# A change to a kernel

A Trainium2 kernel in raw Bass for eight cores. Each change is traced through the code before it is run; then its result is given, and at the end why.

## The inputs

From the reference program:

~~~python
D_MODEL = 1024
BATCH = 8
SEQ = 2048
DEPTH = 4
N_META = 16
MIX_W = D_MODEL
ATT_W = MIX_W // 2
REC_W = MIX_W - ATT_W
ATT_HEAD_DIM = 64
N_ATT_HEADS = ATT_W // ATT_HEAD_DIM
N_REC_BLOCKS = 8
REC_BLOCK = REC_W // N_REC_BLOCKS
CONV_WIDTH = 4
RG_C = 8.0
D_FF = 4 * D_MODEL
Q_BLOCK = 128
NORM_EPS = 1e-6
D_IN = 3 * ATT_W + N_ATT_HEADS + 2 * REC_W
def setup_inputs(seed: int = 0) -> dict:
    key = jax.random.key(seed)
    ks = jax.random.split(key, 24)
    f32 = jnp.float32
    L = DEPTH
    nrm = lambda k, shape, s: (jax.random.normal(k, shape, f32) * s)
    x = jax.random.normal(ks[0], (BATCH, SEQ, D_MODEL), f32)
    meta = nrm(ks[1], (N_META, D_MODEL), 1.0)
    attn_norm_g = 1.0 + nrm(ks[2], (L, D_MODEL), 0.02)
    w_in = nrm(ks[3], (L, D_MODEL, D_IN), D_MODEL ** -0.5)
    b_f = jax.random.uniform(ks[4], (L, N_ATT_HEADS), f32, 1.0, 5.0)
    conv_w = nrm(ks[5], (L, CONV_WIDTH, REC_W), CONV_WIDTH ** -0.5)
    conv_b = nrm(ks[6], (L, REC_W), 0.02)
    w_gate_a = nrm(ks[7], (L, N_REC_BLOCKS, REC_BLOCK, REC_BLOCK), REC_BLOCK ** -0.5)
    b_gate_a = nrm(ks[8], (L, REC_W), 0.02)
    w_gate_x = nrm(ks[9], (L, N_REC_BLOCKS, REC_BLOCK, REC_BLOCK), REC_BLOCK ** -0.5)
    b_gate_x = nrm(ks[10], (L, REC_W), 0.02)
    u = jax.random.uniform(ks[11], (L, REC_W), f32, 0.9, 0.999)
    a_base = u ** (1.0 / RG_C)
    lru_L = jnp.log(a_base) - jnp.log1p(-a_base)
    attn_out_g = 1.0 + nrm(ks[12], (L, ATT_W), 0.02)
    rec_out_g = 1.0 + nrm(ks[13], (L, REC_W), 0.02)
    w_out = nrm(ks[14], (L, MIX_W, D_MODEL), (MIX_W * 2 * DEPTH) ** -0.5)
    mlp_norm_g = 1.0 + nrm(ks[15], (L, D_MODEL), 0.02)
    w_up = nrm(ks[16], (L, D_MODEL, D_FF), D_MODEL ** -0.5)
    w_down = nrm(ks[17], (L, D_FF, D_MODEL), (D_FF * 2 * DEPTH) ** -0.5)
    final_g = 1.0 + nrm(ks[18], (D_MODEL,), 0.02)
    return {"x": x, "meta": meta, "attn_norm_g": attn_norm_g, "w_in": w_in,
            "b_f": b_f, "conv_w": conv_w, "conv_b": conv_b,
            "w_gate_a": w_gate_a, "b_gate_a": b_gate_a,
            "w_gate_x": w_gate_x, "b_gate_x": b_gate_x, "lru_L": lru_L,
            "attn_out_g": attn_out_g, "rec_out_g": rec_out_g, "w_out": w_out,
            "mlp_norm_g": mlp_norm_g, "w_up": w_up, "w_down": w_down,
            "final_g": final_g}
~~~

## The kernel

This version passes the check below. Parts that the changes do not touch are left out, as marked.

~~~python
import numpy as np
import concourse.bass as bass
import concourse.mybir as mybir
from concourse.bass_utils import run_bass_kernel_spmd
F32 = mybir.dt.float32
BF16 = mybir.dt.bfloat16
AF = mybir.ActivationFunctionType
ALU = mybir.AluOpType
DEPTH = 4
T = 2064
S = 2048
D = 1024
# ... lines 13 to 17 left out
TT = [(0, 512), (512, 512), (1024, 512), (1536, 384), (1920, 144)]
BACK = (4, 3, 2, 1, 0)
KT = [(128 * i, 128) for i in range(16)] + [(2048, 16)]
NWB = 6
WCOLS = 256
LAST = DEPTH - 1
class Count:
    def __init__(self, nc, name, keys, step=1):
        self.sem = nc.alloc_semaphore(name)
        self.step = step
        self.at = {}
# ... lines 29 to 33 left out
    def up(self, key):
        self.done += self.step
        assert self.at[key] == self.done, (key, self.at[key], self.done)
        return self.sem, self.step
# ... lines 38 to 44 left out
    def wait_ge(self, sem, val):
        if self.had.get(sem.name, 0) < val:
            self.had[sem.name] = val
            self.e.wait_ge(sem, val)
QK_ITEMS = [(w, u, mm, ti) for w in "qk" for u in range(2) for mm in range(2) for ti in range(5)]
def front_fill():
    items = [("f", ti) for ti in range(5)] + [("qk",) + k for k in QK_ITEMS]
# ... lines 52 to 54 left out
FILLS = [it for part in FILL for it in part]
# ... lines 56 to 122 left out
            for c in range(4):
                yield ("mr", n - 1, c)
# ... lines 125 to 145 stand in the diff
    if k0 < t0:
        return 0, 0
    return k0 - t0, nk
# ... lines 149 to 169 left out
WBASE = {"xr": 1544, "yr": 2056, "q": 0, "k": 512, "v": 1024}
# ... lines 171 to 174 left out
def build():
    nc = bass.Bass("TRN2", target_bir_lowering=False)
    nl = DEPTH
    hin = nc.dram_tensor("hin", [T, D], F32, kind="ExternalInput").ap()
    w_in = nc.dram_tensor("w_in", [nl, D, DIN], F32, kind="ExternalInput").ap()
    w_out = nc.dram_tensor("w_out", [nl, D, D], F32, kind="ExternalInput").ap()
    w_up = nc.dram_tensor("w_up", [nl, D, DFF], F32, kind="ExternalInput").ap()
    w_dn = nc.dram_tensor("w_dn", [nl, DFF, D], F32, kind="ExternalInput").ap()
# ... lines 183 to 189 left out
    def sb(name, shape, dt):
        return nc.alloc_sbuf_tensor(name, shape, dt).ap()
    HQ = sb("HQ", [128, 8 * T], F32)
    H = [HQ[:, 8 * t0:8 * (t0 + n)].rearrange("p (c t) -> p c t", t=n) for t0, n in TT]
    Q = [HQ[:, 8 * t0:8 * t0 + 4 * n].bitcast(BF16).rearrange("p (h t) -> p h t", t=n) for t0, n in TT]
    K = [HQ[:, 8 * t0 + 4 * n:8 * t0 + 8 * n].bitcast(BF16).rearrange("p (h t) -> p h t", t=n) for t0, n in TT]
    ZT = sb("ZT", [128, 8, T], BF16)
    HID = sb("HID", [128, 8, T], BF16)
    HIDf = HID.rearrange("p c t -> p (c t)")
    MR = sb("MR", [128, 4, T], BF16)
    WBA = sb("WBA", [128, NWB, 8, WCOLS], BF16)
    WB = [WBA[:, i] for i in range(NWB)]
    ones_bf = sb("ones_bf", [128, 128], BF16)
    mones_bf = sb("mones_bf", [128, 128], BF16)
    neg_bf = sb("neg_bf", [128, 128], BF16)
    id_f = sb("id_f", [128, 128], F32)
    id_bf = sb("id_bf", [128, 128], BF16)
    EPSB = sb("EPSB", [128, 1], F32)
    QRT = sb("QRT", [128, 1], F32)
    PPt = [sb("PP%d" % i, [128, NPP], F32) for i in range(2)]
    GA = [sb("GA%d" % i, [128, 4, 128], BF16) for i in range(2)]
    GX = [sb("GX%d" % i, [128, 4, 128], BF16) for i in range(2)]
# ... lines 212 to 218 stand in the diff
    PSA = nc.alloc_psum_tensor("ps", [128, 8, 512], F32).ap()
    PS = [PSA[:, i] for i in range(8)]
    off = [0]
    def take(shape, dtype):
        n = int(np.prod(shape[1:]))
        nb = (n * (4 if dtype == F32 else 2) + 31) // 32 * 32
        assert off[0] + nb <= arena_bytes, (off[0], nb, arena_bytes)
        a = ARENA[:, off[0] // 4:(off[0] + nb) // 4]
        off[0] += nb
        if dtype != F32:
            a = a.bitcast(dtype)
        a = a[:, 0:n]
        return a.rearrange("p (a b) -> p a b", b=shape[2]) if len(shape) == 3 else a
    STL = [take([128, 1024], F32) for _ in range(2)]
    off[0] = 0
    RX = take([128, 4, 515], F32)
    RC = take([128, 4, 512], F32)
    RCB = take([128, 4, 512], BF16)
# ... lines 237 to 247 stand in the diff
    FRS = take([128, 512], F32)
    MRf = MR.rearrange("p c t -> p (c t)").bitcast(F32)
    STO = [MRf[:, 1024 * i:1024 * i + 1024] for i in range(2)]
# ... lines 251 to 256 stand in the diff
    FP = [FPa[:, k] for k in range(3)]
    V = HIDf[:, 0:17 * 768].rearrange("p (i c) -> p i c", c=768)
    Vh = HIDf[:, 0:17 * 768].rearrange("p (i a b d) -> p i a b d", a=4, b=3, d=64)
    C = lambda name, keys, step=1: Count(nc, name, keys, step)
    layers = range(nl)
# ... lines 262 to 266 left out
    HRE = [C("s_hre%d" % j, layers, 16) for j in range(5)]
# ... lines 268 to 275 left out
    norms = []
    norms += [(0, 0, j) for j in range(5)]
    for l in layers:
        norms += [(l, 1, j) for j in BACK]
# ... lines 280 to 288 stand in the diff
    qk = QK_ITEMS
    KQP = C("s_qk_pe", [(l,) + k for l in layers for k in qk])
# ... lines 291 to 297 left out
    KFA = C("s_f_act", [(l, ti) for l in layers for ti in range(6)])
    KFD = C("s_f_dve", [(l, k) for l in layers for k in ("c", "p0", "d0", "p1", "d1", "p2")])
# ... lines 300 to 307 stand in the diff
    om = [(ti, m) for ti in BACK for m in range(8)]
# ... lines 309 to 314 stand in the diff
    KUD = C("s_up_dve", [(l,) + k for l in layers for k in ups])
    UPS = list(UPI)
    dns = [(l, g) + k for l in layers for g in range(4) for k in down_order(l, g)]
    DNI = {k: i for i, k in enumerate(dns)}
# ... lines 319 to 327 left out
        t0, n = TT[ti]
# ... lines 329 to 342 left out
    def weights(eng, l, name, g, u):
        j = UIDX[l, name, g, u]
        eng.wait_ge(*WL[WSLOT[j]][j])
        return WB[WSLOT[j]]
    def hready(eng, l, which, kc, t0, n):
# ... lines 348 to 353 left out
        elif which == 1:
            eng.wait_ge(*KPD[l, win_of(t0), kc])
        else:
# ... lines 357 to 362 stand in the diff
    def blocks_upto(ti):
        return blocks_of(ti)[-1][0]
    def pool():
        e = Once(nc.gpsimd)
        k = 0
        for a, v in ((ones_bf, 1.0), (mones_bf, -1.0), (EPSB, EPS), (QRT, 0.25), (neg_bf, -131072.0), (id_f, 1.0), (id_bf, 1.0),
# ... lines 369 to 377 left out
        def load_units(upto):
            while issued[0] < min(len(UNITS), upto):
# ... lines 380 to 383 left out
                if name == "o":
                    src = w_out[l, :, u * WCOLS:(u + 1) * WCOLS]
                elif name == "up":
                    src = w_up[l, :, g * 1024 + u * WCOLS:g * 1024 + (u + 1) * WCOLS]
                elif name == "dn":
                    src = w_dn[l, g * 1024:(g + 1) * 1024, u * WCOLS:(u + 1) * WCOLS]
                else:
                    src = w_in[l, :, WBASE[name] + u * WCOLS:WBASE[name] + (u + 1) * WCOLS]
# ... lines 392 to 422 left out
    def sp():
        e = Once(nc.sync)
        def load_params(l):
            i = l % 2
            if l >= 2:
                e.wait_ge(*KRD[l - 2, "mr", 4, 3])
                e.wait_ge(*KFA[l - 2, 4])
                e.wait_ge(*KND[l - 2, 0])
# ... lines 431 to 440 left out
        def gate_rows(l):
# ... lines 442 to 450 left out
            for j, (t0, n) in enumerate(TT):
                e.wait_ge(*HSP[j][l])
                e.wait_ge(*ND[(l, 0, j), 7])
                nc.sync.dma_start(out=Q[j][64:70], in_=fq[:, :, t0:t0 + n]).then_inc(sem, 16)
                nc.sync.dma_start(out=K[j][64:70], in_=fk[:, :, t0:t0 + n]).then_inc(sem, 16)
        def reload(l):
# ... lines 457 to 463 stand in the diff
            if i >= 2:
                e.wait_ge(*LT[i - 2, 1])
# ... lines 466 to 468 left out
        for dst, src in ((fq[3:6], ones_bf), (fk[0:3], mones_bf)):
            rows = dst.rearrange("k h t -> (k h t)").rearrange("(r c) -> r c", c=128)
            for r0, nr in ((0, 128), (128, 128), (256, 128), (384, 3)):
                nc.sync.dma_start(out=rows[r0:r0 + nr], in_=src[0:nr, :]).then_inc(sem, 16)
        for l in layers:
# ... lines 474 to 476 left out
            if l + 1 < nl:
                e.wait_ge(*KPD[l, 0, 7])
                load_params(l + 1)
        for b, (t0, n) in enumerate(KT):
# ... lines 481 to 488 left out
    def pe():
        e = Once(nc.tensor)
        mm_ = nc.tensor.matmul
        e.wait_ge(*CONST.all)
        def norm(m):
            l, which, j = m
            n = TT[j][1]
            ps = PS[norm_bank(m)]
            if which == 0 and l > 0 and j < 2:
# ... lines 498 to 511 stand in the diff
            e.wait_ge(*HIN[i % 2][i])
            for g in range(2):
                ps3 = PS[(2 * i + g) % 4].rearrange("p (a b) -> p a b", b=128)
                if i >= 2 and g == 0:
                    e.wait_ge(*LA_[i - 2])
                elif i >= 2:
# ... lines 518 to 522 left out
            for j in range(5):
                if i == blocks_upto(j):
                    norm((0, 0, j))
        for l in layers:
            par = l % 2
            def xy(step, n, c):
                t0, N = TT[n]
                k = XY.index((step, n, c))
# ... lines 531 to 537 stand in the diff
                    e.wait_ge(*KRA[(l, "x") + XY[k - 2][1:]])
                else:
                    e.wait_ge(*KRA[(l, "gelu") + XY[k - 2][1:]])
                for kc in range(8):
                    x = mm_(PS[4 + k % 2][:, 0:N], lhsT=w[:, kc, (c % 2) * 128:(c % 2) * 128 + 128], rhs=ZT[:, kc, t0:t0 + N],
                            start=(kc == 0), stop=(kc == 7))
                x.then_inc(*KRP.up((l, step, n, c)))
            def gate(n, c):
# ... lines 546 to 558 left out
                else:
                    e.wait_ge(*KUA[UPS[160 * l - 1]])
                    e.wait_ge(*NA[(l, 0, 4), 8])
                mm_(PS[b][:, 0:N], lhsT=GA[par][:, c, :], rhs=RCB[:, c, 0:N], start=True, stop=True)
                mm_(PS[b + 1][:, 0:N], lhsT=GX[par][:, c, :], rhs=RCB[:, c, 0:N], start=True, stop=True).then_inc(
# ... lines 564 to 571 left out
            def fill(it):
                k = FILLS.index(it)
                ps = PS[6 + k % 2]
# ... lines 575 to 582 left out
                if it[0] == "f":
# ... lines 584 to 586 left out
                    x.then_inc(*KFP.up((l, it[1])))
                else:
                    _, w_, u, mm, ti = it
                    w = weights(e, l, w_, 0, u)
                    for kc in range(8):
                        x = mm_(ps[:, 0:n], lhsT=w[:, kc, mm * 128:mm * 128 + 128], rhs=ZT[:, kc, t0:t0 + n],
                                start=(kc == 0), stop=(kc == 7))
# ... lines 594 to 599 stand in the diff
                xy("xr", 1, c)
            for n in range(5):
# ... lines 602 to 618 left out
            for i, (t0, nk) in enumerate(KT):
                weights(e, l, "v", 0, 0)
                weights(e, l, "v", 0, 1)
                ps = PS[4 + i % 4]
# ... lines 623 to 637 left out
            e.wait_ge(*KRA[l, "n1", 4])
            e.wait_ge(*FQK[l])
# ... lines 640 to 701 stand in the diff
                        continue
                    t0, n = TT[ti]
# ... lines 704 to 711 stand in the diff
                        x = mm_(PS[k % 4][:, 0:n], lhsT=w[:, kc, mm * 128:mm * 128 + 128], rhs=ZT[:, kc, t0:t0 + n],
                                start=(kc == 0), stop=(kc == 7))
                    x.then_inc(*KUP.up((l, g, u, mm, ti)))
                for (u, mm, ti) in down_order(l, g):
# ... lines 716 to 719 left out
                    if k - 160 * l < 4:
                        e.wait_ge(*NA[(l, 1, 0), 8])
                    else:
                        e.wait_ge(*KDD[dns[k - 4]])
                    for kc in range(8):
# ... lines 725 to 735 stand in the diff
            e.wait_ge(*KSA[ti, kc])
            if ti > 0 and kc == 0:
                e.wait_ge(*KSA[ti - 1, 8])
            elif kc == 0:
                e.wait_ge(*KUA[UPS[-1]])
            nc.tensor.matmul(PS[3][:, 0:n], lhsT=ones_bf, rhs=FSQ[(8 * ti + kc) % 3][:, 0:n], start=(kc == 0), stop=(kc == 7)).then_inc(
                *KSS.up((ti, kc)))
        for b, tb, nb in blocks_of(ti):
            for g in range(2):
                q = 2 * b + g
                p3 = PS[q % 3].rearrange("p (a b) -> p a b", b=128)
                e.wait_ge(*KSY[b])
                if q >= 3:
                    if (q - 3) % 2 == 0:
                        e.wait_ge(*KS0[(q - 3) // 2])
                    else:
                        e.wait_ge(*KS1[(q - 3) // 2])
                for j in range(4):
                    x = nc.tensor.transpose(p3[0:nb, j, :], FY[b % 2][:, 4 * g + j, 0:nb], id_f)
                x.then_inc(*KST.up((b, g)))
    def act():
        e = Once(nc.scalar)
        act_ = nc.scalar.activation
        e.wait_ge(*CONST.all)
        def norm(m):
# ... lines 761 to 773 stand in the diff
            e.wait_ge(*NA[m, 8])
            act_(out=NRS[:, 0:n], in_=NRS[:, 0:n], func=AF.Exp, scale=-0.5).then_inc(*NA.up((m, 9)))
        for i, (t0, n) in enumerate(KT):
            ps3 = PS[(2 * i) % 4].rearrange("p (a b) -> p a b", b=128)
            e.wait_ge(*LT[i, 0])
            w = win_of(t0)
            act_(out=H[w][:, 0:4, t0 - TT[w][0]:t0 - TT[w][0] + n], in_=ps3[:, :, 0:n], func=AF.Copy).then_inc(*LA_.up(i))
# ... lines 781 to 783 left out
        for l in layers:
            par = l % 2
            PP = PPt[par]
# ... lines 787 to 789 left out
            act_(out=SM[:, 16:20], in_=PP[:, 28:32], func=AF.Exp, scale=-1.0).then_inc(*KRA.up((l, "sp1")))
            e.wait_ge(*KRA[l, "sp1"])
            act_(out=SM[:, 16:20], in_=SM[:, 16:20], func=AF.Ln, bias=1.0).then_inc(*KRA.up((l, "sp2")))
# ... lines 793 to 802 left out
            def evict(it):
                t0, n = TT[it[-1]]
                ps = PS[6 + FILLS.index(it) % 2]
# ... lines 806 to 815 left out
                else:
                    _, w_, u, mm, ti = it
# ... lines 818 to 820 left out
                    dst = Q[ti] if w_ == "q" else K[ti]
# ... lines 822 to 850 left out
            for n in range(5):
# ... lines 852 to 871 left out
                act_(out=RM[:, :, 0:N], in_=RA[:, :, 0:N], func=AF.Square).then_inc(*KRA.up((l, "aa", n)))
                evict(FILL[n + 1][1])
                e.wait_ge(*KRA[l, "aa", n])
                act_(out=RM[:, :, 0:N], in_=RM[:, :, 0:N], func=AF.Ln, bias=QRT, scale=-0.25).then_inc(*KRA.up((l, "ln", n)))
                evict(FILL[n + 1][2])
                e.wait_ge(*KRA[l, "ln", n])
                act_(out=RM[:, :, 0:N], in_=RM[:, :, 0:N], func=AF.Exp, scale=0.5).then_inc(*KRA.up((l, "mult", n)))
# ... lines 879 to 892 left out
            for i, (t0, nk) in enumerate(KT):
                if i % 2 == 0:
# ... lines 895 to 898 left out
                    e.wait_ge(*KVP[l, i])
# ... lines 900 to 945 stand in the diff
                act_(out=RL[k % 4][:, 0:n], in_=PS[k % 4][:, 0:n], func=AF.Relu).then_inc(*KUA.up((l, g, u, mm, ti)))
            for ti, (t0, n) in enumerate(TT):
                if l + 1 < nl:
                    norm((l + 1, 0, ti))
                    continue
                for kc in range(8):
# ... lines 952 to 955 left out
                    act_(out=FSQ[k % 3][:, 0:n], in_=H[ti][:, kc, :], func=AF.Square).then_inc(*KSA.up((ti, kc)))
# ... lines 957 to 959 left out
                act_(out=FRS[:, 0:n], in_=PS[3][:, 0:n], func=AF.Ln, bias=EPSB, scale=1.0 / D).then_inc(*KSA.up((ti, 8)))
                e.wait_ge(*KSA[ti, 8])
                act_(out=FRS[:, 0:n], in_=FRS[:, 0:n], func=AF.Exp, scale=-0.5).then_inc(*KSA.up((ti, 9)))
                for b, tb, nb in blocks_of(ti):
# ... lines 964 to 966 left out
                    act_(out=STO[b % 2][0:nb, 0:512], in_=PS[(2 * b) % 3][0:nb, :], func=AF.Copy).then_inc(*KS0.up(b))
    def dve():
# ... lines 969 to 975 stand in the diff
            e.wait_ge(*PPL[l % 2][l])
            e.wait_ge(*NA[m, 9])
            for kc in range(8):
                hready(e, l, which, kc, t0, n)
                v.scalar_tensor_tensor(out=ZT[:, kc, t0:t0 + n], in0=H[j][:, kc, :], scalar=PPt[l % 2][:, gcol + kc:gcol + kc + 1],
                                       in1=NRS[:, 0:n], op0=ALU.mult, op1=ALU.mult).then_inc(*ND.up((m, kc)))
        for i, (t0, n) in enumerate(KT):
            ps3 = PS[(2 * i + 1) % 4].rearrange("p (a b) -> p a b", b=128)
            e.wait_ge(*LT[i, 1])
            w = win_of(t0)
# ... lines 986 to 992 stand in the diff
            e.wait_ge(*KRA[l, "sp2"])
            v.tensor_scalar(out=SM[:, 0:4], in0=SM[:, 16:20], scalar1=-4.0, scalar2=None, op0=ALU.mult).then_inc(*KRD.up((l, "sm0", -1)))
            v.tensor_scalar(out=SM[:, 8:16], in0=PP[:, 20:28], scalar1=0.5, scalar2=None, op0=ALU.mult).then_inc(*KRD.up((l, "sm1", -1)))
            if l > 0:
                e.wait_ge(*KFA[l - 1, 4])
            v.tensor_scalar(out=SM[0:8, 20:21], in0=PP[0:8, 64:65], scalar1=-1.0, scalar2=None, op0=ALU.mult).then_inc(*KRD.up((l, "sm2", -1)))
            v.memset(RX[:, :, 0:3], 0.0).then_inc(*KRD.up((l, "halo", -1)))
            def conv(n, c):
# ... lines 1001 to 1005 left out
                v.tensor_scalar(out=RC[:, c, 0:N], in0=RX[:, c, 3:3 + N], scalar1=PP[:, c * 4 + 3:c * 4 + 4],
                                scalar2=PP[:, 16 + c:17 + c], op0=ALU.mult, op1=ALU.add).then_inc(*KRD.up((l, "c0", n, c)))
                for kk in (2, 1, 0):
                    e.wait_ge(*KRD[l, "c%d" % (2 - kk), n, c])
                    v.scalar_tensor_tensor(out=RC[:, c, 0:N], in0=RX[:, c, kk:kk + N], scalar=PP[:, c * 4 + kk:c * 4 + kk + 1],
                                           in1=RC[:, c, 0:N], op0=ALU.mult, op1=ALU.add).then_inc(*KRD.up((l, "c%d" % (3 - kk), n, c)))
# ... lines 1012 to 1028 left out
            for n in range(6):
# ... lines 1030 to 1043 left out
                if n < 5:
                    N = TT[n][1]
                    for c in range(4):
                        e.wait_ge(*KRA[l, "mult", n])
                        e.wait_ge(*KRD[l, "u1", n, c])
                        v.tensor_tensor(out=RI[:, c, 0:N], in0=RI[:, c, 0:N], in1=RM[:, c, 0:N], op=ALU.mult).then_inc(*KRD.up((l, "u2", n, c)))
# ... lines 1050 to 1052 left out
                        v.tensor_tensor_scan(out=RM[:, c, 0:N], data0=RA[:, c, 0:N], data1=RI[:, c, 0:N],
                                             initial=0.0 if n == 0 else HL[:, c:c + 1], op0=ALU.mult, op1=ALU.add).then_inc(
# ... lines 1055 to 1057 left out
                if n == 4:
                    e.wait_ge(*KFA[l, 5])
                    v.tensor_tensor_scan(out=FC, data0=FL, data1=FL, initial=0.0, op0=ALU.add, op1=ALU.max).then_inc(*KFD.up((l, "c")))
                    e.wait_ge(*KFD[l, "c"])
                    v.tensor_scalar(out=FP[0], in0=FC, scalar1=8.0, scalar2=None, op0=ALU.mult).then_inc(*KFD.up((l, "p0")))
                    e.wait_ge(*KFD[l, "p0"])
                    v.scalar_tensor_tensor(out=FL, in0=FC, scalar=8.0, in1=FP[0], op0=ALU.mult, op1=ALU.subtract).then_inc(*KFD.up((l, "d0")))
# ... lines 1065 to 1067 left out
                    v.tensor_tensor(out=FC, in0=FL, in1=FP[1], op=ALU.subtract).then_inc(*KFD.up((l, "d1")))
                    e.wait_ge(*KFD[l, "d1"])
# ... lines 1070 to 1075 stand in the diff
                if i % 2 == 1:
# ... lines 1077 to 1121 stand in the diff
                for (u, mm, ti) in down_order(l, g):
                    t0, n = TT[ti]
                    m = 2 * u + mm
                    e.wait_ge(*KDP[l, g, u, mm, ti])
                    if g > 0:
                        e.wait_ge(*KDD[l, g - 1, u, mm, ti])
                    v.tensor_tensor(out=H[ti][:, m, :], in0=PS[4 + DNI[l, g, u, mm, ti] % 4][:, 0:n], in1=H[ti][:, m, :],
# ... lines 1129 to 1135 stand in the diff
                            if b >= 2:
                                e.wait_ge(*KST[b - 2, 1])
                            for kc in range(8):
                                x = v.scalar_tensor_tensor(out=FY[b % 2][:, kc, 0:nb], in0=H[ti][:, kc, tb - t0:tb - t0 + nb],
                                                           scalar=PP[:, 52 + kc:53 + kc], in1=FRS[:, tb - t0:tb - t0 + nb],
# ... lines 1141 to 1145 left out
                            v.tensor_copy(out=STO[b % 2][0:nb, 512:1024], in_=PS[(2 * b + 1) % 3][0:nb, :]).then_inc(*KS1.up(b))
# ... lines 1147 to 1165 left out
    for kc in range(8):
# ... lines 1167 to 1188 left out
~~~

## The check

Each version is built for the chip and then run in the instruction-level simulator with its race detector on. The run must end, and the outputs must be finite and agree with the reference within bounds. A version can fail by a data race, a semaphore race, a deadlock, NaN or inf, wrong values, a read of memory that it has not written, or a refusal by the build. The simulator fills memory that was never written with NaN and refuses most reads of bytes that still belong to an earlier tile. The race detector takes semaphore waits and drains, with what follows from them, as order. Queue order serves between TensorE's matmuls and transposes, except in the row-tile case below; on another engine it does not order a compute instruction's write after an earlier compute instruction's read, whatever the distance. It also counts as data races, when nothing orders them, two engines on one PSUM bank and 32-partition quadrant, reads included; two matmuls from different row tiles of one tiling mode into one bank and quadrant; and two Pool instructions in which different Q7 cores both read or both write the same 16 partitions, the cores being counted from each operand's start partition. A wait on an engine's compute instruction covers its earlier compute instructions. Most reads of SBUF or PSUM bytes last written under another tensor's name are refused, padding included.

## Change 1, to the kernel above

~~~diff
--- before.py
+++ after.py
@@ -125,21 +125,39 @@
 def win_of(t):
     return min(t // 512, 3) if t < 1920 else 4
 def att_order():
-    items = []
+    slots, fill, first = [], {}, {}
     for J in BACK:
-        first = len(items)
+        first[J] = len(slots)
+        keys = [i for i, (k0, _) in enumerate(KT) if k0 < sum(TT[J])]
+        if J == 4:
+            keys = [tuple(keys[i:i + 2]) for i in range(0, len(keys), 2)]
+        else:
+            keys = [(i,) for i in keys]
         for p in range(4):
-            for i, (k0, _) in enumerate(KT):
-                if k0 < sum(TT[J]):
-                    items.append(("s", J, p, i))
+            slots += [("s", J, p, k) for k in keys]
         if J < 4:
-            items.insert(first + 4, ("n", J + 1, 0, 0))
-    items += [("gap", 0, 0, 0)] * 2 + [("n", 0, 0, 0)]
-    return items
-ITEMS = att_order()
+            slots.insert(first[J] + 8, ("n", J + 1, 0, ()))
+    end = len(slots)
+    slots += [("gap", 0, 0, ())] * 5 + [("n", 0, 0, ())] + [("gap", 0, 0, ())] * 16
+    for J, a, d, z in ((4, first[3] + 12, 5, first[3] + 56), (3, first[2] + 12, 4, first[2] + 46), (2, first[1] + 11, 2, first[1] + 31)):
+        for m in range(8):
+            fill[a + d * m] = ("out", J, m)
+        fill[z] = ("n2", J)
+    at = [first[0] + 12, first[0] + 14, end, end + 1, end + 2, end + 3, end + 6, end + 7]
+    for m in range(8):
+        fill[at[m]] = ("out", 1, m)
+    at = [end + 8, end + 9, end + 10, end + 12, end + 13, end + 14, end + 15, end + 16]
+    for m in range(8):
+        fill[at[m]] = ("out", 0, m)
+    fill[end + 11] = ("n2", 1)
+    return slots, fill
+ITEMS, OFILL = att_order()
+OFILLS = [OFILL[t] for t in sorted(OFILL)] + [("n2", 0)]
 NIT = len(ITEMS)
 LASTK = [max(i for i in range(17) if KT[i][0] < a + n) for a, n in TT]
 GRP = [(J, p) for J in BACK for p in range(4)]
+GEND = {t: GRP.index(it[1:3]) for t, it in enumerate(ITEMS) if it[0] == "s" and it[3][-1] == LASTK[it[1]]}
+SLAST = {J: max(t for t, it in enumerate(ITEMS) if it[0] == "s" and it[1] == J) for J in BACK}
 def att_cols(J, i):
     k0, nk = KT[i]
     t0, n = TT[J]
@@ -212,7 +230,6 @@
     WF = [sb("WF%d" % i, [128, 8, 8], BF16) for i in range(2)]
     SM = sb("SM", [128, 64], F32)
     HL = sb("HL", [128, 4], F32)
-    NSQ = [sb("nsq%d" % i, [128, 512], BF16) for i in range(2)]
     NRS = sb("nrs", [128, 512], F32)
     arena_bytes = (nc.sbuf_bytes_remaining - 64) // 32 * 32
     ARENA = sb("ARENA", [128, arena_bytes // 4], F32)
@@ -237,11 +254,11 @@
     RSQ = take([128, 4, 512], BF16)
     RRS = take([128, 512], F32)
     off[0] = 0
-    PT = [take([128, 2, 512], BF16) for _ in range(3)]
-    LN = [take([128, 512], F32) for _ in range(2)]
-    OT = take([128, 4, 512], F32)
-    ASQ = take([128, 4, 512], BF16)
+    PT = [take([128, 2, 512], BF16) for _ in range(4)]
+    OT = take([128, 5, 512], F32)
     ARS = take([128, 512], F32)
+    off[0] = arena_bytes - 8192
+    NSQ = take([128, 8, 512], BF16)
     off[0] = 0
     RL = [take([128, 512], F32) for _ in range(4)]
     FSQ = [take([128, 512], BF16) for _ in range(3)]
@@ -251,6 +268,8 @@
     FY = [MRf[:, 2048 + 1024 * i:3072 + 1024 * i].rearrange("p (c t) -> p c t", t=128) for i in range(2)]
     RG4 = [HIDf[:, 8 * T - 4096 * (4 - i):8 * T - 4096 * (3 - i)].bitcast(F32).rearrange("p (c t) -> p c t", t=512) for i in range(4)]
     RA, RI, RM, RG = RG4
+    LN = [HIDf[:, 17 * 768 + 1024 * i:17 * 768 + 1024 * i + 1024].bitcast(F32) for i in range(2)]
+    ASQ = ZT[:, 4:8, 0:512]
     FL = HQ[96:104, 0:T]
     FC = HQ[96:104, T:2 * T]
     FPa = HQ[96:104, 2 * T:2 * T + 3 * T // 2].bitcast(BF16).rearrange("p (k t) -> p k t", t=T)
@@ -280,9 +299,10 @@
         if l + 1 < nl:
             norms += [(l + 1, 0, j) for j in range(5)]
     NIDX = {k: i for i, k in enumerate(norms)}
-    NA = C("s_nrm_act", [(m, kc) for m in norms for kc in range(10)])
-    NP = C("s_nrm_pe", [(m, kc) for m in norms for kc in range(8)])
+    NA = C("s_nrm_act", [(m, kc) for m in norms for kc in (range(10) if m[1] == 0 else (8, 9))])
+    NP = C("s_nrm_pe", norms)
     ND = C("s_nrm_dve", [(m, kc) for m in norms for kc in range(8)])
+    NQ = C("s_nrm_sq", [(m, kc) for m in norms if m[1] == 1 for kc in range(8)])
     KRP = C("s_rec_pe", [(l,) + k for l in layers for k in front_pe()])
     KRA = C("s_rec_act", [(l,) + k for l in layers for k in front_act()])
     KRD = C("s_rec_dve", [(l,) + k for l in layers for k in front_dve()])
@@ -300,8 +320,9 @@
     KSP = C("s_att_s", [(l, t) for l in layers for t in range(NIT) if ITEMS[t][0] != "gap"])
     KEA = C("s_att_exp", [(l, t) for l in layers for t in range(NIT) if ITEMS[t][0] == "s"])
     KOP = C("s_att_o", [(l, t) for l in layers for t in range(NIT) if ITEMS[t][0] == "s"])
-    KLA = C("s_att_ln", [(l,) + k + (s,) for l in layers for k in GRP for s in range(3)])
-    KOD = C("s_att_od", [(l,) + k + (s,) for l in layers for k in GRP for s in range(3)])
+    KEV = C("s_att_ev", [(l, g, k) for l in layers for g in range(20) for k in range(4)])
+    KLA = C("s_att_ln", [(l, g, s) for l in layers for g in range(20) for s in range(2)])
+    KOD = C("s_att_od", [(l, g, s) for l in layers for g in range(20) for s in range(2)])
     KNA = C("s_att_nln", [(l, J) for l in layers for J in BACK])
     KNB = C("s_att_nexp", [(l, J) for l in layers for J in BACK])
     KND = C("s_att_nd", [(l, J) for l in layers for J in BACK])
@@ -309,6 +330,7 @@
     KPP = C("s_out_pe", [(l,) + k for l in layers for k in om])
     KPD = C("s_out_dve", [(l,) + k for l in layers for k in om])
     ups = [(g, u, mm, ti) for g in range(4) for u in range(4) for mm in range(2) for ti in BACK]
+    ups[0:10] = [(0, 0, mm, ti) for mm in range(2) for ti in (4, 3, 2, 1)] + [(0, 0, mm, 0) for mm in range(2)]
     UPI = {(l,) + k: i + 160 * l for l in layers for i, k in enumerate(ups)}
     KUP = C("s_up_pe", [(l,) + k for l in layers for k in ups])
     KUA = C("s_up_act", [(l,) + k for l in layers for k in ups])
@@ -357,6 +379,8 @@
             eng.wait_ge(*KDD[l - 1, 3, kc // 2, kc % 2, win_of(t0)])
     def norm_bank(m):
         l, which, j = m
+        if which == 1:
+            return 6 + OFILLS.index(("n2", j)) % 2
         if which == 0 and l > 0:
             return j % 2
         return 4 + j % 2
@@ -457,7 +481,7 @@
             for j in BACK:
                 t0, n = TT[j]
                 e.wait_ge(*HSP[j][l])
-                e.wait_ge(*KSP[l, ITEMS.index(("s", j, 3, LASTK[j]))])
+                e.wait_ge(*KSP[l, SLAST[j]])
                 nc.sync.dma_start(out=HQ[:, 8 * t0:8 * (t0 + n)], in_=hsp[j, :, 0:8 * n]).then_inc(*HRE[j].up(l))
         load_params(0)
         for i, (t0, n) in enumerate(KT):
@@ -498,14 +522,13 @@
                 e.wait_ge(*KUA[UPS[160 * l - 1]])
             elif which == 0 and j >= 2:
                 e.wait_ge(*NA[(l, which, j - 2), 8])
-            elif which == 1 and j < 3:
-                e.wait_ge(*NA[(l, which, j + 2), 8])
-            elif which == 1:
-                e.wait_ge(*KOD[l, 0, 3, 1])
             for kc in range(8):
-                e.wait_ge(*NA[m, kc])
-                mm_(ps[:, 0:n], lhsT=ones_bf, rhs=NSQ[(8 * NIDX[m] + kc) % 2][:, 0:n], start=(kc == 0), stop=(kc == 7)).then_inc(
-                    *NP.up((m, kc)))
+                if which == 0:
+                    e.wait_ge(*NA[m, kc])
+                else:
+                    e.wait_ge(*NQ[m, kc])
+                x = mm_(ps[:, 0:n], lhsT=ones_bf, rhs=NSQ[:, kc, 0:n], start=(kc == 0), stop=(kc == 7))
+            x.then_inc(*NP.up(m))
         def zready(l, which, t0, n):
             e.wait_ge(*ND[(l, which, win_of(t0 + n - 1)), 7])
         for i, (t0, n) in enumerate(KT):
@@ -531,7 +554,7 @@
                 w = weights(e, l, step, 0, c // 2)
                 zready(l, 0, t0, N)
                 if k < 2 and l == 0:
-                    e.wait_ge(*NA[(0, 0, 4), 8])
+                    e.wait_ge(*NA[(0, 0, 4 - k), 8])
                 elif k < 2:
                     e.wait_ge(*KDD[dns[160 * l - 1]])
                 elif XY[k - 2][0] == "xr":
@@ -594,6 +617,8 @@
                     x.then_inc(*KQP.up((l, w_, u, mm, ti)))
             for c in range(4):
                 xy("xr", 0, c)
+                if l > 0 and c == 1:
+                    norm((l, 0, 4))
             for it in FILL[0]:
                 fill(it)
             for c in range(4):
@@ -640,62 +665,77 @@
             e.wait_ge(*KVA[l, 16])
             e.wait_ge(*KVD[l, 15])
             e.wait_ge(*KVO[l])
-            for t in range(NIT + 2):
-                if t < NIT and ITEMS[t][0] != "gap":
-                    kind, J, p, i = ITEMS[t]
-                    ps2 = PSA[:, 2 * (t % 2):2 * (t % 2) + 2]
-                    n = TT[J][1]
-                    if t >= 2:
-                        if ITEMS[t - 2][0] == "s":
-                            e.wait_ge(*KEA[l, t - 2])
-                        elif ITEMS[t - 2][0] == "n":
-                            e.wait_ge(*KNA[l, ITEMS[t - 2][1]])
-                    if kind == "s":
-                        k0, nk = KT[i]
-                        q0, nd = att_cols(J, i)
-                        w = win_of(k0)
-                        k0 -= TT[w][0]
-                        for ab in range(2):
-                            h = 2 * p + ab
-                            x = mm_(ps2[0:nk, ab, q0:n], lhsT=K[w][0:70, h, k0:k0 + nk], rhs=Q[J][0:70, h, q0:n], start=True, stop=(nd == 0))
-                            if nd > 0:
-                                x = mm_(ps2[0:nk, ab, q0:q0 + nd], lhsT=id_bf[:, 0:nk], rhs=neg_bf[:, 0:nd], start=False, stop=True)
-                        x.then_inc(*KSP.up((l, t)))
-                    else:
-                        e.wait_ge(*KOD[l, J, 3, 2])
-                        for c in range(4):
-                            x = mm_(ps2[:, 0, 0:n], lhsT=ones_bf, rhs=ASQ[:, c, 0:n], start=(c == 0), stop=(c == 3))
-                        x.then_inc(*KSP.up((l, t)))
+            def scores(t):
+                _, J, p, keys = ITEMS[t]
+                ps2 = PSA[:, 2 * (t % 2):2 * (t % 2) + 2]
+                n = TT[J][1]
+                for z, i in enumerate(keys):
+                    k0, nk = KT[i]
+                    q0, nd = att_cols(J, i)
+                    w = win_of(k0)
+                    k0 -= TT[w][0]
+                    for ab in range(2):
+                        h = 2 * p + ab
+                        ps = ps2[0:nk, z, ab * n:ab * n + n] if J == 4 else ps2[0:nk, ab, 0:n]
+                        x = mm_(ps[:, q0:n], lhsT=K[w][0:70, h, k0:k0 + nk], rhs=Q[J][0:70, h, q0:n], start=True, stop=(nd == 0))
+                        if nd > 0:
+                            x = mm_(ps[:, q0:q0 + nd], lhsT=id_bf[:, 0:nk], rhs=neg_bf[:, 0:nd], start=False, stop=True)
+                x.then_inc(*KSP.up((l, t)))
+            def attnorm(t):
+                J = ITEMS[t][1]
+                n = TT[J][1]
+                e.wait_ge(*KOD[l, GRP.index((J, 3)), 1])
+                for c in range(4):
+                    x = mm_(PS[2 * (t % 2)][:, 0:n], lhsT=ones_bf, rhs=ASQ[:, c, 0:n], start=(c == 0), stop=(c == 3))
+                x.then_inc(*KSP.up((l, t)))
+            def values(t):
+                _, J, p, keys = ITEMS[t]
+                n = TT[J][1]
+                g = GRP.index((J, p))
+                e.wait_ge(*KEA[l, t])
+                if keys[0] == 0 and g >= 1:
+                    e.wait_ge(*KEV[l, g - 1, 3])
+                for z, i in enumerate(keys):
+                    nk = KT[i][1]
+                    q0, _ = att_cols(J, i)
+                    for ab in range(2):
+                        pt = PT[t % 4][0:nk, z, ab * n:ab * n + n] if J == 4 else PT[t % 4][0:nk, ab, 0:n]
+                        x = mm_(PS[4 + ab][:, q0:n], lhsT=V[0:nk, i, 192 * p + 64 * ab:192 * p + 64 * ab + 128],
+                                rhs=pt[:, q0:n], start=(i == 0), stop=(i == LASTK[J]))
+                x.then_inc(*KOP.up((l, t)))
+            def outproj(J, m):
+                t0, n = TT[J]
+                q = OFILLS.index(("out", J, m))
+                w = weights(e, l, "o", 0, m // 2)
+                e.wait_ge(*KND[l, J])
+                if q >= 2 and OFILLS[q - 2][0] == "out":
+                    e.wait_ge(*KPD[(l,) + OFILLS[q - 2][1:]])
+                elif q >= 2:
+                    e.wait_ge(*NA[(l, 1, OFILLS[q - 2][1]), 8])
+                for kc in range(8):
+                    rhs = ZT[:, kc, t0:t0 + n] if kc < 4 else MR[:, kc - 4, t0:t0 + n]
+                    x = mm_(PS[6 + q % 2][:, 0:n], lhsT=w[:, kc, (m % 2) * 128:(m % 2) * 128 + 128], rhs=rhs,
+                            start=(kc == 0), stop=(kc == 7))
+                x.then_inc(*KPP.up((l, J, m)))
+            def n2(J):
+                q = OFILLS.index(("n2", J))
+                e.wait_ge(*KPD[(l,) + OFILLS[q - 2][1:]])
+                norm((l, 1, J))
+            for t in range(NIT):
                 if t >= 2 and ITEMS[t - 2][0] == "s":
-                    kind, J, p, i = ITEMS[t - 2]
-                    n = TT[J][1]
-                    nk = KT[i][1]
-                    q0, nd = att_cols(J, i)
-                    g = GRP.index((J, p))
-                    acc = PS[4 + 2 * (g % 2):6 + 2 * (g % 2)]
                     e.wait_ge(*KEA[l, t - 2])
-                    if i == 0 and g >= 2:
-                        e.wait_ge(*KOD[(l,) + GRP[g - 2] + (1,)])
-                    for ab in range(2):
-                        x = mm_(acc[ab][:, q0:n], lhsT=V[0:nk, i, 192 * p + 64 * ab:192 * p + 64 * ab + 128],
-                                rhs=PT[(t - 2) % 3][0:nk, ab, q0:n], start=(i == 0), stop=(i == LASTK[J]))
-                    x.then_inc(*KOP.up((l, t - 2)))
-            for ti in BACK:
-                t0, n = TT[ti]
-                e.wait_ge(*KND[l, ti])
-                for m in range(8):
-                    w = weights(e, l, "o", 0, m // 2)
-                    q = om.index((ti, m))
-                    if q >= 4:
-                        e.wait_ge(*KPD[(l,) + om[q - 4]])
-                    else:
-                        e.wait_ge(*KNA[l, 0])
-                    for kc in range(8):
-                        rhs = ZT[:, kc, t0:t0 + n] if kc < 4 else MR[:, kc - 4, t0:t0 + n]
-                        x = mm_(PS[q % 4][:, 0:n], lhsT=w[:, kc, (m % 2) * 128:(m % 2) * 128 + 128], rhs=rhs,
-                                start=(kc == 0), stop=(kc == 7))
-                    x.then_inc(*KPP.up((l, ti, m)))
-                norm((l, 1, ti))
+                elif t >= 2 and ITEMS[t - 2][0] == "n":
+                    e.wait_ge(*KNA[l, ITEMS[t - 2][1]])
+                if ITEMS[t][0] == "s":
+                    scores(t)
+                elif ITEMS[t][0] == "n":
+                    attnorm(t)
+                if t >= 2 and ITEMS[t - 2][0] == "s":
+                    values(t - 2)
+                if t in OFILL and OFILL[t][0] == "out":
+                    outproj(*OFILL[t][1:])
+                elif t in OFILL:
+                    n2(OFILL[t][1])
             for g in range(4):
                 for (g_, u, mm, ti) in ups:
                     if g_ != g:
@@ -704,8 +744,10 @@
                     k = UPI[l, g, u, mm, ti]
                     w = weights(e, l, "up", g, u)
                     zready(l, 1, t0, n)
+                    if k - 160 * l == 2:
+                        n2(0)
                     if k - 160 * l < 4:
-                        e.wait_ge(*KPD[(l,) + om[36 + k - 160 * l]])
+                        e.wait_ge(*KNA[l, 0])
                     else:
                         e.wait_ge(*KUA[UPS[k - 4]])
                     for kc in range(8):
@@ -725,11 +767,10 @@
                         x = mm_(PS[4 + k % 4][:, 0:n], lhsT=w[:, kc, mm * 128:mm * 128 + 128], rhs=HID[:, kc, t0:t0 + n],
                                 start=(kc == 0), stop=(kc == 7))
                     x.then_inc(*KDP.up((l, g, u, mm, ti)))
-                    if g == 3 and u == 3 and mm == 1:
-                        if l + 1 < nl:
-                            norm((l + 1, 0, ti))
-                        else:
-                            pe_finish(e, ti)
+                    if l + 1 < nl and g == 3 and ti > 0 and (u, mm) == (1, 1):
+                        norm((l + 1, 0, ti - 1))
+                    if l + 1 == nl and g == 3 and (u, mm) == (3, 1):
+                        pe_finish(e, ti)
     def pe_finish(e, ti):
         t0, n = TT[ti]
         for kc in range(8):
@@ -761,13 +802,15 @@
             l, which, j = m
             t0, n = TT[j]
             for kc in range(8):
-                k = 8 * NIDX[m] + kc
                 hready(e, l, which, kc, t0, n)
-                if k >= 2:
-                    m2 = norms[(k - 2) // 8]
-                    e.wait_ge(*NP[m2, (k - 2) % 8])
-                act_(out=NSQ[k % 2][:, 0:n], in_=H[j][:, kc, :], func=AF.Square).then_inc(*NA.up((m, kc)))
-            e.wait_ge(*NP[m, 7])
+                if NIDX[m] > 0:
+                    e.wait_ge(*NP[norms[NIDX[m] - 1]])
+                act_(out=NSQ[:, kc, 0:n], in_=H[j][:, kc, :], func=AF.Square).then_inc(*NA.up((m, kc)))
+            normexp(m)
+        def normexp(m):
+            l, which, j = m
+            n = TT[j][1]
+            e.wait_ge(*NP[m])
             if NIDX[m] > 0:
                 e.wait_ge(*ND[norms[NIDX[m] - 1], 7])
             act_(out=NRS[:, 0:n], in_=PS[norm_bank(m)][:, 0:n], func=AF.Ln, bias=EPSB, scale=1.0 / D).then_inc(*NA.up((m, 8)))
@@ -900,46 +943,49 @@
                     act_(out=Vh[0:nk, i, :, 0:3:2, :], in_=PS[4 + i % 4][0:nk, :].rearrange("p (a b d) -> p a b d", a=4, b=2),
                          func=AF.Copy).then_inc(*KVA.up((l, i)))
             e.wait_ge(*KRD[l, "mr", 4, 3])
-            for t in range(NIT + 2):
-                if t < NIT and ITEMS[t][0] != "gap":
-                    kind, J, p, i = ITEMS[t]
-                    n = TT[J][1]
-                    ps2 = PSA[:, 2 * (t % 2):2 * (t % 2) + 2]
+            for t in range(NIT):
+                kind, J, p, keys = ITEMS[t]
+                n = TT[J][1]
+                ps2 = PSA[:, 2 * (t % 2):2 * (t % 2) + 2]
+                if kind == "s":
+                    nk = KT[keys[0]][1]
+                    q0, nd = att_cols(J, keys[-1])
                     e.wait_ge(*KSP[l, t])
-                    if kind == "s":
-                        nk = KT[i][1]
-                        q0, nd = att_cols(J, i)
-                        if t >= 3 and ITEMS[t - 3][0] == "s":
-                            e.wait_ge(*KOP[l, t - 3])
-                        elif t >= 4:
-                            e.wait_ge(*KOP[l, t - 4])
-                        act_(out=PT[t % 3][0:nk, :, q0:n], in_=ps2[0:nk, :, q0:n], func=AF.Exp, scale=0.125).then_inc(*KEA.up((l, t)))
+                    if t >= 4 and ITEMS[t - 4][0] == "s":
+                        e.wait_ge(*KOP[l, t - 4])
+                    elif t >= 5:
+                        e.wait_ge(*KOP[l, t - 5])
+                    if J < 4:
+                        src, dst = ps2[0:nk, :, q0:n], PT[t % 4][0:nk, :, q0:n]
+                    elif len(keys) == 2:
+                        src, dst = ps2[0:nk, :, 0:2 * n], PT[t % 4][0:nk, :, 0:2 * n]
                     else:
-                        if J < 4:
-                            e.wait_ge(*KND[l, J + 1])
-                        act_(out=ARS[:, 0:n], in_=ps2[:, 0, 0:n], func=AF.Ln, bias=EPSB, scale=1.0 / 512).then_inc(*KNA.up((l, J)))
-                        e.wait_ge(*KNA[l, J])
-                        act_(out=ARS[:, 0:n], in_=ARS[:, 0:n], func=AF.Exp, scale=-0.5).then_inc(*KNB.up((l, J)))
-                if t >= 2 and ITEMS[t - 2][0] == "s":
-                    kind, J, p, i = ITEMS[t - 2]
-                    if i == LASTK[J]:
-                        n = TT[J][1]
-                        g = GRP.index((J, p))
-                        acc = PS[4 + 2 * (g % 2):6 + 2 * (g % 2)]
-                        ln = LN[g % 2]
-                        e.wait_ge(*KOP[l, t - 2])
-                        if g >= 2:
-                            e.wait_ge(*KOD[(l,) + GRP[g - 2] + (1,)])
-                        act_(out=ln[0:64, 0:n], in_=acc[0][64:128, 0:n], func=AF.Ln).then_inc(*KLA.up((l, J, p, 0)))
-                        act_(out=ln[64:128, 0:n], in_=acc[1][0:64, 0:n], func=AF.Ln).then_inc(*KLA.up((l, J, p, 1)))
-                        e.wait_ge(*KLA[l, J, p, 1])
-                        act_(out=ln[:, 0:n], in_=ln[:, 0:n], func=AF.Exp, scale=-1.0).then_inc(*KLA.up((l, J, p, 2)))
-            for j in BACK:
-                norm((l, 1, j))
+                        src = ps2[0:nk, 0, 0:2 * n].rearrange("p (a q) -> p a q", a=2)[:, :, q0:n]
+                        dst = PT[t % 4][0:nk, 0, 0:2 * n].rearrange("p (a q) -> p a q", a=2)[:, :, q0:n]
+                    act_(out=dst, in_=src, func=AF.Exp, scale=0.125).then_inc(*KEA.up((l, t)))
+                elif kind == "n":
+                    e.wait_ge(*KSP[l, t])
+                    if J < 4:
+                        e.wait_ge(*KND[l, J + 1])
+                    act_(out=ARS[:, 0:n], in_=ps2[:, 0, 0:n], func=AF.Ln, bias=EPSB, scale=1.0 / 512).then_inc(*KNA.up((l, J)))
+                    e.wait_ge(*KNA[l, J])
+                    act_(out=ARS[:, 0:n], in_=ARS[:, 0:n], func=AF.Exp, scale=-0.5).then_inc(*KNB.up((l, J)))
+                if t - 4 in GEND:
+                    g = GEND[t - 4]
+                    n = TT[GRP[g][0]][1]
+                    ln = LN[g % 2][:, 0:n]
+                    e.wait_ge(*KEV[l, g, 3])
+                    act_(out=ln, in_=ln, func=AF.Ln).then_inc(*KLA.up((l, g, 0)))
+                    e.wait_ge(*KLA[l, g, 0])
+                    act_(out=ln, in_=ln, func=AF.Exp, scale=-1.0).then_inc(*KLA.up((l, g, 1)))
+                if t - 1 in OFILL and OFILL[t - 1][0] == "n2":
+                    normexp((l, 1, OFILL[t - 1][1]))
             e.wait_ge(*KND[l, 0])
             for (g, u, mm, ti) in ups:
                 n = TT[ti][1]
                 k = UPI[l, g, u, mm, ti]
+                if k - 160 * l == 2:
+                    normexp((l, 1, 0))
                 e.wait_ge(*KUP[l, g, u, mm, ti])
                 if k >= 4:
                     e.wait_ge(*KUD[UPS[k - 4]])
@@ -969,7 +1015,7 @@
         e = Once(nc.vector)
         v = nc.vector
         e.wait_ge(*CONST.all)
-        def norm(m):
+        def normmul(m):
             l, which, j = m
             t0, n = TT[j]
             gcol = 36 if which == 0 else 44
@@ -986,7 +1032,7 @@
             v.tensor_copy(out=H[w][:, 4:8, t0 - TT[w][0]:t0 - TT[w][0] + n], in_=ps3[:, :, 0:n]).then_inc(*LD_.up(i))
             for j in range(5):
                 if i == blocks_upto(j):
-                    norm((0, 0, j))
+                    normmul((0, 0, j))
         for l in layers:
             par = l % 2
             PP = PPt[par]
@@ -1070,6 +1116,15 @@
                     v.tensor_copy(out=FP[2], in_=FC).then_inc(*KFD.up((l, "p2")))
                 if 1 <= n < 5:
                     recout(n - 1)
+            def outadd(J, m):
+                n = TT[J][1]
+                e.wait_ge(*HRE[J][l])
+                e.wait_ge(*KPP[l, J, m])
+                v.tensor_tensor(out=H[J][:, m, :], in0=PS[6 + OFILLS.index(("out", J, m)) % 2][:, 0:n], in1=H[J][:, m, :], op=ALU.add).then_inc(
+                    *KPD.up((l, J, m)))
+                e.wait_ge(*KPD[l, J, m])
+                e.wait_ge(*NP[norms[NIDX[l, 1, J] - 1]])
+                v.tensor_tensor(out=NSQ[:, m, 0:n], in0=H[J][:, m, :], in1=H[J][:, m, :], op=ALU.mult).then_inc(*NQ.up(((l, 1, J), m)))
             for i, (t0, nk) in enumerate(KT):
                 if i == 5:
                     recout(4)
@@ -1077,45 +1132,52 @@
                     e.wait_ge(*KVP[l, i])
                     v.tensor_copy(out=Vh[0:nk, i, :, 0:3:2, :], in_=PS[4 + i % 4][0:nk, :].rearrange("p (a b d) -> p a b d", a=4, b=2)).then_inc(
                         *KVD.up((l, i)))
-            for t in range(NIT + 2):
-                if t < NIT and ITEMS[t][0] == "n":
+            for t in range(NIT):
+                if ITEMS[t][0] == "n":
                     J = ITEMS[t][1]
                     t0, n = TT[J]
                     e.wait_ge(*KNB[l, J])
                     for c in range(4):
-                        x = v.scalar_tensor_tensor(out=ZT[:, c, t0:t0 + n], in0=OT[:, c, 0:n], scalar=PP[:, 60 + c:61 + c],
+                        x = v.scalar_tensor_tensor(out=ZT[:, c, t0:t0 + n], in0=OT[:, GRP.index((J, c)) % 5, 0:n], scalar=PP[:, 60 + c:61 + c],
                                                    in1=ARS[:, 0:n], op0=ALU.mult, op1=ALU.mult)
                     x.then_inc(*KND.up((l, J)))
-                if t >= 2 and ITEMS[t - 2][0] == "s":
-                    kind, J, p, i = ITEMS[t - 2]
-                    if i == LASTK[J]:
-                        n = TT[J][1]
-                        g = GRP.index((J, p))
-                        acc = PS[4 + 2 * (g % 2):6 + 2 * (g % 2)]
-                        ln = LN[g % 2]
-                        e.wait_ge(*KLA[l, J, p, 2])
-                        if J < 4:
-                            e.wait_ge(*KND[l, J + 1])
-                        v.tensor_tensor(out=OT[0:64, p, 0:n], in0=acc[0][0:64, 0:n], in1=ln[0:64, 0:n], op=ALU.mult).then_inc(*KOD.up((l, J, p, 0)))
-                        v.tensor_tensor(out=OT[64:128, p, 0:n], in0=acc[1][64:128, 0:n], in1=ln[64:128, 0:n], op=ALU.mult).then_inc(
-                            *KOD.up((l, J, p, 1)))
-                        e.wait_ge(*KOD[l, J, p, 1])
-                        if J < 4:
-                            e.wait_ge(*KSP[l, ITEMS.index(("n", J + 1, 0, 0))])
-                        v.tensor_tensor(out=ASQ[:, p, 0:n], in0=OT[:, p, 0:n], in1=OT[:, p, 0:n], op=ALU.mult).then_inc(*KOD.up((l, J, p, 2)))
-            for ti in BACK:
-                e.wait_ge(*HRE[ti][l])
-                for m in range(8):
-                    e.wait_ge(*KPP[l, ti, m])
-                    v.tensor_tensor(out=H[ti][:, m, :], in0=PS[om.index((ti, m)) % 4][:, 0:TT[ti][1]], in1=H[ti][:, m, :], op=ALU.add).then_inc(
-                        *KPD.up((l, ti, m)))
-                norm((l, 1, ti))
+                if t - 2 in GEND:
+                    g = GEND[t - 2]
+                    J, p = GRP[g]
+                    n = TT[J][1]
+                    ln, ot = LN[g % 2], OT[:, g % 5]
+                    e.wait_ge(*KOP[l, t - 2])
+                    if g >= 5:
+                        e.wait_ge(*KND[l, GRP[g - 5][0]])
+                    if g >= 2:
+                        e.wait_ge(*KOD[l, g - 2, 0])
+                    v.tensor_copy(out=ln[0:64, 0:n], in_=PS[4][64:128, 0:n]).then_inc(*KEV.up((l, g, 0)))
+                    v.tensor_copy(out=ln[64:128, 0:n], in_=PS[5][0:64, 0:n]).then_inc(*KEV.up((l, g, 1)))
+                    v.tensor_copy(out=ot[0:64, 0:n], in_=PS[4][0:64, 0:n]).then_inc(*KEV.up((l, g, 2)))
+                    v.tensor_copy(out=ot[64:128, 0:n], in_=PS[5][64:128, 0:n]).then_inc(*KEV.up((l, g, 3)))
+                if t - 5 in GEND:
+                    g = GEND[t - 5]
+                    J, p = GRP[g]
+                    n = TT[J][1]
+                    ln, ot = LN[g % 2], OT[:, g % 5]
+                    e.wait_ge(*KLA[l, g, 1])
+                    v.tensor_tensor(out=ot[:, 0:n], in0=ot[:, 0:n], in1=ln[:, 0:n], op=ALU.mult).then_inc(*KOD.up((l, g, 0)))
+                    e.wait_ge(*KOD[l, g, 0])
+                    if J < 4:
+                        e.wait_ge(*KSP[l, ITEMS.index(("n", J + 1, 0, ()))])
+                    v.tensor_tensor(out=ASQ[:, p, 0:n], in0=ot[:, 0:n], in1=ot[:, 0:n], op=ALU.mult).then_inc(*KOD.up((l, g, 1)))
+                if t - 1 in OFILL and OFILL[t - 1][0] == "out":
+                    outadd(*OFILL[t - 1][1:])
+                if t - 3 in OFILL and OFILL[t - 3][0] == "n2":
+                    normmul((l, 1, OFILL[t - 3][1]))
             for g in range(4):
                 for (g_, u, mm, ti) in ups:
                     if g_ != g:
                         continue
                     t0, n = TT[ti]
                     r = RL[UPI[l, g, u, mm, ti] % 4]
+                    if UPI[l, g, u, mm, ti] - 160 * l == 2:
+                        normmul((l, 1, 0))
                     e.wait_ge(*KUA[l, g, u, mm, ti])
                     v.tensor_tensor(out=HID[:, 2 * u + mm, t0:t0 + n], in0=r[:, 0:n], in1=r[:, 0:n], op=ALU.mult).then_inc(
                         *KUD.up((l, g, u, mm, ti)))
@@ -1129,7 +1191,7 @@
                                     op=ALU.add).then_inc(*KDD.up((l, g, u, mm, ti)))
                     if g == 3 and m == 7:
                         if l + 1 < nl:
-                            norm((l + 1, 0, ti))
+                            normmul((l + 1, 0, ti))
                             continue
                         for b, tb, nb in blocks_of(ti):
                             e.wait_ge(*KSA[ti, 9])
~~~

### Trace

1. The diff in order.
   - `att_order` now returns slots plus `OFILL`. J=4 pairs keys; out-projections and `n2` norms are placed at slot numbers.
   - `NSQ` moves from two tensors to the ARENA tail (8 chunks). PT becomes 4 deep, OT 5 slots, `LN` goes into HID, `ASQ` into ZT.
   - `NP` counts once per norm; `NQ`, `KEV` are new; `KLA`, `KOD` are reindexed by group.
   - `ups[0:10]` is reordered. `norm_bank` gives banks 6/7 for which == 1. The reload waits on `SLAST`.
   - PE: the norm body, xr's bank wait, norm 4 after two xr, the attention loop with interleaved `outproj`/`n2`, and the down/norm placement all change.
   - ACT: `norm`/`normexp` are split, exp handles pairs, and Ln/Exp of denominators run on copied rows.
   - DVE: `outadd` squares into `NSQ`; evacuation copies and `normmul` sit at delayed slots.

2. Slot numbers. J=4 has 17 keys, so 9 tuples, times 4 head pairs = 36; first[3]=36. J=3 (keys below 1920) has 15 x 4 + 1 = 61; first[2]=97. J=2 has 12 x 4 + 1 = 49; first[1]=146. J=1 has 8 x 4 + 1 = 33; first[0]=179. J=0 has 4 x 4 + 1 = 17; end=196. After it come 5 gaps, `n` at 201, then 16 gaps, so NIT=218.
   Fills: out(4,m) at 48+5m to 83, n2(4) at 92; out(3,m) at 109+4m to 137, n2(3) at 143; out(2,m) at 157+2m to 171, n2(2) at 177. None collide. out(1,m) at 191, 193, 196, 197, 198, 199, 202, 203. out(0,m) at 204, 205, 206, 208 to 212, and n2(1) at 207. `OFILLS` is sorted by slot with n2(0) appended.

3. Arena. The front takes RX 8256, RC 8192, RCB 4096, RSQ 4096, RRS 2048, in all 26688 bytes as printed. PT 8192 + OT 10240 + ARS 2048 end at 20480. Named tensors sum to roughly 182000 bytes of about 212992, so the tail `NSQ` probably starts above 20480 and shares bytes with RSQ/RRS. Can an outadd write `NSQ` while RRS is still read? ACT waits `KRD[l, "mr", 4, 3]` before its first exp; PE waits `KEA` before values; `outadd` waits `KPP`, which follows from those. It closes.

4. `LN` is HIDf 13056 to 15104, past V's 17 x 768 = 13056. It lies in the old RG block, dead after "mr". MLP writes of HID chunks 6 and 7 come after `KUA`, which follows from the attention. `ASQ` is ZT chunks 4 to 7, columns 0:512, window 0. `normmul((l,1,0))` rewrites these after `NA` of norm 0, behind attnorm for J=0. Both close.

5. PSUM. Scores use banks 0 to 3, accumulators 4 and 5, fills 6 and 7. The group's first values matmul waits `KEV[l, g - 1, 3]`, all four evacuation copies. The first four ups wait `KNA[l, 0]`, which covers the earlier exps on ACT. The Trainium skill makes two engines in one bank and quadrant an error; these waits keep them apart.

6. PE at the end of a layer: `norm((l + 1, 0, ti - 1))` runs after the down (1,1) of window ti. Assuming down_order goes window by window at g = 3 (its body is left out), that down waits on the previous window's (3,1), whose `KDD` DVE posts before blocking in `normmul`. Norm 4 follows two xr, which need only the last `KDD` and `ND` of window 0. No cycle shows there.

7. The new waits in `outadd` against `n2`. DVE runs `outadd(J, m)`: the add posts `KPD.up((l, J, m))`, then `e.wait_ge(*NP[norms[NIDX[l, 1, J] - 1]])`, then the square into `NSQ`. PE runs `n2(J)`: `e.wait_ge(*KPD[(l,) + OFILLS[q - 2][1:]])`, then `norm`, whose last matmul posts `NP`. Does each window's norm get issued without needing an outadd of the next window?
   First, J=4: outadd waits `NP` of (l,0,4), long posted. n2(4) at 92 has `OFILLS[q-2]` = out(4,6). Fine.
   Middle, J=3: outadd(3,0) waits `NP` of (l,1,4), posted at 92, before slot 109. n2(3) waits out(3,6). Fine. J=2 is alike.

8. J=1 and J=0. outadd(1,m) waits `NP` of (l,1,2), issued at slot 177, before 191. For J=0 the previous entry in `norms` is (l,1,1), because the list adds `(l, 1, j) for j in BACK`. The fills near the end are out(0,0) at 204, out(0,1) at 205, out(0,2) at 206, n2(1) at 207. So for n2(1), `OFILLS[q - 1]` is out(0,2) and `OFILLS[q - 2]` is out(0,1).

9. The machine on layer 0 at that point. PE issues out(0,0) at 204 and out(0,1) at 205; their bank waits name out(1,6) and out(1,7). At 206 out(0,2) needs `KPD` of (0,0).
   DVE at slot 205 runs outadd(0,0): it posts `KPD` (0,0), then waits for `NP[(0,1,1)]`. Nothing later on DVE can pass that wait, so outadd(0,1), due at slot 206, does not run and `KPD` (0,1) is never posted.
   PE at 207 enters `n2(1)` and waits for `KPD[(0, 0, 1)]` before `norm((0, 1, 1))`. Only that norm posts `NP[(0,1,1)]`.

10. Can another line break it? `KPD` is posted only in `outadd`, in `om` order, one step per add, so the count cannot reach (0,1) through another increment. `NP` is posted once per norm by PE. `Once.wait_ge` skips only values already waited for; DVE's earlier largest `NP` wait was (0,1,2), PE's earlier largest `KPD` wait was (0,0), both smaller. The squares by DVE for norm (0,1,1) came earlier, in outadd(1,m), so `NQ` is not the obstacle. The cycle stands: DVE waits for PE's norm 1, PE waits for DVE's add of out(0,1).

11. Weighing. Buffer moves and bank reuse close on the printed waits. The cycle of step 9 lies on straight-line queue order with no schedule freedom, and is met in layer 0 before any output is written. The forecast is a hang: PE stuck at `n2(1)`, DVE stuck in `outadd(0, 0)`.

Verdict before the run: it deadlocks (chance of passing: 3 in 100).

### Result

The version deadlocked.

~~~text
DeadlockException: Deadlock detected!
simulate(): machine quiescent with 5 timeline(s) still parked — deadlock:
  Core 0: DVE waits for PE, PE waits for DVE.
  Core 0: DVE is stuck at I-32114 (EventSemaphore, just before kernel.py:1127): s_nrm_pe (Sem132) is 8 and must be >= 9. PE I-3734 (Matmult, kernel.py:530) would add 1, but comes 16 instructions after I-3718, where PE is stuck; 31 more instructions would add to it.
  Core 0: PE is stuck at I-3718 (EventSemaphore, just before kernel.py:530): s_out_dve (Sem158) is 33 and must be >= 34. DVE I-32117 (TensorTensor, kernel.py:1123) would add 1, but comes 3 instructions after I-32114, where DVE is stuck; 126 more instructions would add to it.
  Core 0: SP is stuck at I-586 (EventSemaphore, just before kernel.py:456): s_out_dve (Sem158) is 33 and must be >= 40. DVE I-32117 (TensorTensor, kernel.py:1123) would add 1, but comes 3 instructions after I-32114, where DVE is stuck; 126 more instructions would add to it.
  Core 0: ACT is stuck at I-25457 (EventSemaphore, just before kernel.py:816): s_nrm_pe (Sem132) is 8 and must be >= 9. PE I-3734 (Matmult, kernel.py:530) would add 1, but comes 16 instructions after I-3718, where PE is stuck; 31 more instructions would add to it.
  Core 0: PL is stuck at I-121 (EventSemaphore, just before kernel.py:416): s_out_pe (Sem157) is 35 and must be >= 36. PE I-3743 (Matmult, kernel.py:717) would add 1, but comes 25 instructions after I-3718, where PE is stuck; 124 more instructions would add to it.
~~~

## Trying a fix

Step 9 found it: DVE's s_nrm_pe 8, needing 9, is outadd(0, 0) awaiting norm (0,1,1). PE's s_out_dve 33, needing 34, is n2(1) awaiting out(0,1). At most two J=0 projections may precede n2(1), so that its bank wait names out(0,0), already posted.

~~~diff
--- before.py
+++ after.py
@@ -147,8 +147,8 @@
     for m in range(8):
         fill[at[m]] = ("out", 1, m)
-    at = [end + 8, end + 9, end + 10, end + 12, end + 13, end + 14, end + 15, end + 16]
+    at = [end + 8, end + 9, end + 11, end + 12, end + 13, end + 14, end + 15, end + 16]
     for m in range(8):
         fill[at[m]] = ("out", 0, m)
-    fill[end + 11] = ("n2", 1)
+    fill[end + 10] = ("n2", 1)
     return slots, fill
 ITEMS, OFILL = att_order()
~~~

n2(1) now waits for out(0,0), whose add posts before DVE blocks; its norm then frees DVE. out(0,2) follows with out(0,1) as bank predecessor, and out(0,3) waits for NA of norm 1, which ACT reaches at slot 207. Banks and counts follow OFILLS. The earlier windows already place their norm first. The remaining risk is a fault in the layer end or the arena overlaps that the deadlock hid. Chance of passing: 80 in 100.

The patched version passed the check.

The pass confirms that placing n2(1) between out(0,1) and out(0,2) removes the hang, and that nothing hidden behind it fails the check; the patched version was not run on a chip. The patch cures the fault and adds no wait. It gives up one slot of distance between out(1,7) and n2(1), and out(0,2) now follows the norm. The printed fills of the other windows show no second place to mend.

## Why change 1 failed

The rule that decides the case is the code's own queue order: an engine posts nothing that stands behind a wait it cannot pass. The Trainium skill's page "Debugging Trainium Hangs" lists unsatisfiable semaphore waits as a cause of hangs, so a chip would hang too (not run).

Before the change, PE ran `norm((l, 1, ti))` right after that window's own eight projections, and no wait that PE had to pass before it issued a norm needed an add queued on DVE behind DVE's wait for that norm.

The trace in hindsight. Steps 8 to 10 decided it, and they hold. Step 6's "need only" is too strong, because `xy` also calls `w = weights(e, l, step, 0, c // 2)`, which waits for a weight load; the forecast did not rest on it. The recount agrees: slots 36, 97, 146, 179, 196, NIT 218, arena sums 26688 and 20480.

Step 6 rested on the left-out body of `down_order`, and said so. Step 3 rested on an approximate total, because `NPP` and the value of `nc.sbuf_bytes_remaining` are not printed. The patched version keeps the new buffer layout, the bank 6/7 use and the down/norm placement, so its pass settles those doubts for the check, not for a chip.

To carry over. When a change reorders work on two engines that wait for each other, list both queues in order. For each wait, check that nothing the other engine must pass before it posts the awaited increment needs something queued behind this wait. Here each norm's own wait for an add, and every wait for an add before it on PE, must name an add that DVE posts before it waits for that norm.
